# A change to a kernel

A Trainium2 kernel in Tile. Each change is traced through the code before it is run; then its result is given, and at the end why.

## The inputs

From the reference program:

~~~python
D_MODEL = 1024
BATCH = 1
SEQ = 1024
DEPTH = 1
CHUNK = 64
CONV_DIM = D_MODEL
CONV_WIDTH = 31
GLA_HEADS = 4
GLA_DK = D_MODEL // 2
GLA_DV = D_MODEL
GLA_HK = GLA_DK // GLA_HEADS
GLA_HV = GLA_DV // GLA_HEADS
GATE_RANK = 16
GATE_TAU = 16.0
N_GROUPS = 8
EXPERTS_PER_GROUP = 8
N_EXPERTS = N_GROUPS * EXPERTS_PER_GROUP
TOP_K = 2
D_EXPERT = D_MODEL // 2
MOE_BLOCK = 128
LN_EPS = 1e-5
RMS_EPS = 1e-6
DEEPNORM_ALPHA = (2.0 * DEPTH) ** 0.25
DEEPNORM_BETA = (8.0 * DEPTH) ** -0.25
IN_SPLITS = (CONV_DIM, CONV_DIM, GLA_DK, GLA_DK, GLA_DV, GLA_DV, GATE_RANK, D_MODEL, D_MODEL)
D_IN_PROJ = sum(IN_SPLITS)
kernel_name = "hybrid_conv_gla_hmoe_deepnorm"
_drawn_inputs = setup_inputs
def setup_inputs(seed: int = 0) -> dict:
    key = jax.random.key(seed)
    ks = jax.random.split(key, 26)
    L = DEPTH
    def nrm(k, shape, scale):
        return jax.random.normal(k, shape, jnp.float32) * scale
    return {
        "x": nrm(ks[0], (BATCH, SEQ, D_MODEL), 1.0),
        "w_in": nrm(ks[1], (L, D_MODEL, D_IN_PROJ), D_MODEL ** -0.5),
        "b_in": nrm(ks[2], (L, D_IN_PROJ), 0.02),
        "conv_w": nrm(ks[3], (L, CONV_WIDTH, CONV_DIM), CONV_WIDTH ** -0.5),
        "conv_b": nrm(ks[4], (L, CONV_DIM), 0.02),
        "conv_ln_g": 1.0 + nrm(ks[5], (L, CONV_DIM), 0.05),
        "conv_ln_b": nrm(ks[6], (L, CONV_DIM), 0.02),
        "w_conv_out": nrm(ks[7], (L, CONV_DIM, D_MODEL), CONV_DIM ** -0.5),
        "b_conv_out": nrm(ks[8], (L, D_MODEL), 0.02),
        "w_gate_up": nrm(ks[9], (L, GATE_RANK, GLA_DK), GATE_RANK ** -0.5),
        "b_gate_up": nrm(ks[10], (L, GLA_DK), 0.1),
        "gla_norm_g": 1.0 + nrm(ks[11], (L, GLA_HEADS, GLA_HV), 0.05),
        "w_gla_out": nrm(ks[12], (L, GLA_DV, D_MODEL), GLA_DV ** -0.5),
        "w_out": nrm(ks[13], (L, D_MODEL, D_MODEL), D_MODEL ** -0.5 * DEEPNORM_BETA),
        "b_out": nrm(ks[14], (L, D_MODEL), 0.02),
        "ln1_g": 1.0 + nrm(ks[15], (L, D_MODEL), 0.05),
        "ln1_b": nrm(ks[16], (L, D_MODEL), 0.02),
        "w_router_group": nrm(ks[17], (L, D_MODEL, N_GROUPS), D_MODEL ** -0.5),
        "b_router_group": nrm(ks[18], (L, N_GROUPS), 0.01),
        "w_router_expert": nrm(ks[19], (L, D_MODEL, N_EXPERTS), D_MODEL ** -0.5),
        "b_router_expert": nrm(ks[20], (L, N_EXPERTS), 0.01),
        "w1": nrm(ks[21], (L, N_EXPERTS, D_MODEL, D_EXPERT), D_MODEL ** -0.5),
        "w3": nrm(ks[22], (L, N_EXPERTS, D_MODEL, D_EXPERT), D_MODEL ** -0.5),
        "w2": nrm(ks[23], (L, N_EXPERTS, D_EXPERT, D_MODEL), D_EXPERT ** -0.5 * DEEPNORM_BETA),
        "ln2_g": 1.0 + nrm(ks[24], (L, D_MODEL), 0.05),
        "ln2_b": nrm(ks[25], (L, D_MODEL), 0.02),
    }
def setup_inputs(seed=0):
    import zlib
    import numpy as np
    out = dict(_drawn_inputs(seed))
    spreads = {}
    factors = {'b_in': 5.677,
     'conv_b': 6.856,
     'conv_ln_g': 4.645,
     'conv_ln_b': 8.0,
     'b_conv_out': 8.0,
     'w_gate_up': 2.948,
     'b_gate_up': 5.679,
     'gla_norm_g': 5.673,
     'b_out': 2.959,
     'b_router_group': 21.689,
     'b_router_expert': 25.761,
     'ln2_b': 2.811}
    for name, (base, spread) in spreads.items():
        noise = np.random.default_rng([zlib.crc32(name.encode()), seed]).standard_normal(out[name].shape)
        drawn = base * np.exp(spread * noise) if base else spread * noise
        out[name] = __import__('jax').numpy.asarray(drawn.astype(out[name].dtype))
    for name, factor in factors.items():
        out[name] = (out[name] * factor).astype(out[name].dtype)
    return out
~~~

## The kernel

This version passes the check below. Parts that the changes do not touch are left out, as marked.

~~~python
import math
from collections import deque
from contextlib import ExitStack
import concourse.bass as bass
import concourse.tile as tile
from concourse import mybir
from concourse._compat import with_exitstack
F32 = mybir.dt.float32
F32R = mybir.dt.float32r
BF16 = mybir.dt.bfloat16
I32 = mybir.dt.int32
AF = mybir.ActivationFunctionType
OP = mybir.AluOpType
AX = mybir.AxisListType
PSUM = bass.MemoryType.PSUM
DRAM = bass.MemoryType.DRAM
SEQ = 1024
DM = 1024
# ... lines 19 to 34 left out
PERL = 1
LAGL = 1
NSTAT = 4
TS = NSTAT // 2
# ... lines 39 to 47 left out
NT = (B32 + 32 * N32) // 128
# ... lines 49 to 51 left out
def _order():
    st = [(i, [(("s", 2 * i), 0, 64), (("s", 2 * i + 1), 64, 64)]) for i in range(TS)]
# ... lines 54 to 63 left out
ORDER = _order()
# ... lines 65 to 68 left out
def tile_block(ctx: ExitStack, tc: tile.TileContext, x, w_in, b_in, conv_w, conv_b, conv_ln_g,
# ... lines 70 to 82 left out
    CP = ctx.enter_context(tc.tile_pool(name="const", bufs=1))
    SP = ctx.enter_context(tc.tile_pool(name="slots", bufs=1))
    DP = ctx.enter_context(tc.tile_pool(name="scratch", bufs=1, space=DRAM))
    ctx.enter_context(tc.manual_schedule())
    def slot(dt, name):
        return SP.tile([128, 2048], dt, tag="slot", name=name, bufs=NS)
# ... lines 89 to 94 left out
    V = nc.vector
    A = nc.scalar
    G = nc.gpsimd
    TE = nc.tensor
# ... lines 99 to 104 left out
    x1_d = DP.tile([SEQ, DM], F32, name="x1_d")
    def dpair(t, j):
        return t[j * 256:(j + 1) * 256, :].rearrange("(c p) t -> p c t", p=128)
    ident = CP.tile([128, 128], F32, name="ident")
# ... lines 109 to 111 left out
    WP = ctxA.enter_context(tc.tile_pool(name="workA", bufs=1))
    PA = ctxA.enter_context(tc.tile_pool(name="psA", bufs=1, space=PSUM))
    ji = WP.tile([128, 128], F32, name="ji", tag="ls", bufs=2)
    G.iota(ji, pattern=[[1, 128]], base=0, channel_multiplier=-1, allow_small_or_imprecise_dtypes=True)
    V.tensor_scalar(ident, ji, 0.0, None, op0=OP.is_equal)
# ... lines 117 to 153 left out
    def run_units(units):
        n = len(units)
        for i, u in enumerate(units):
# ... lines 157 to 163 left out
            done = 0
# ... lines 165 to 176 left out
        TE.matmul(ps, sh, mh, start=first, stop=False)
        TE.matmul(ps, sh, ml, start=False, stop=False)
        TE.matmul(ps, sl, mh, start=False, stop=last)
    def tgroup(h, l, rh, rl, ct, half, evac):
        ps = PA.tile([128, 512], F32, tag="mm", name="psT", bufs=4)
# ... lines 182 to 191 left out
        ps = PA.tile([128, 2, 256], F32, tag="mm", name="psN", bufs=4)
# ... lines 193 to 269 left out
    V.tensor_scalar(ji, ji, 0.0, None, op0=OP.is_lt)
# ... lines 271 to 286 left out
        ps = PA.tile([128, 512], F32, tag="mm", name="psF", bufs=4)
# ... lines 288 to 315 left out
    def z_items(p):
# ... lines 317 to 339 left out
        def parts(i2):
            hold["hl"] = [WP.tile([128, 512], F32R, name="zt", tag="zt", bufs=2) for _ in range(2)]
# ... lines 342 to 366 left out
        def f(ps, i2):
            D = gla["D", p]
            t1 = WP.tile([128, 2, 256], F32, name="zt", tag="zt", bufs=2)
            kb = gla["b", ("k", p)]
            V.tensor_tensor(t1, ps, kb[:, None, :].to_broadcast([128, 2, 256]), op=OP.add)
            if i2 == 0:
                gla["Dh", p], gla["Dl", p] = slot(F32R, f"Dh{p}"), slot(F32R, f"Dl{p}")
            c = slice(i2 * 512, (i2 + 1) * 512)
            t1 = t1.rearrange("p a c -> p (a c)")
            V.tensor_tensor(t1, t1, D[:, c], op=OP.mult)
            A.copy(gla["Dh", p][:, c], t1)
            V.tensor_tensor(gla["Dl", p][:, c], t1, f32(gla["Dh", p][:, c]), op=OP.subtract)
            dve(512)
            dve(512)
            dve(512)
        return f
    def q_evac(p):
        def f(ps, ct, half):
            if ct == 0 and half == 0:
                gla["q", p] = slot(F32, f"q{p}")
            A.activation(pair(gla["q", p])[:, ct, half * 512:(half + 1) * 512], ps, AF.Identity,
                         bias=qb[:, 2 * p + ct:2 * p + ct + 1], scale=HK ** -0.5)
        return f
    def v_evac(h):
        def f(ps, i2):
            if i2 == 0:
                gla["v", h] = slot(F32R, f"vh{h}"), slot(F32R, f"vl{h}")
            vb = gla["b", ("v", h)]
            t1 = WP.tile([128, 512], F32, name="zt", tag="zt", bufs=2)
            V.tensor_tensor(t1.rearrange("p (a c) -> p a c", a=2), ps,
                            vb[:, None, :].to_broadcast([128, 2, 256]), op=OP.add)
            c = slice(i2 * 512, (i2 + 1) * 512)
            vh, vl = gla["v", h]
            A.copy(vh[:, c], t1)
            V.tensor_tensor(vl[:, c], t1, f32(vh[:, c]), op=OP.subtract)
            dve(512)
            dve(512)
        return f
    def head_items(h):
        p, hh = divmod(h, 2)
        st = {}
        def kv(s):
# ... lines 409 to 418 left out
            st[s] = WP.tile([128, 4, 256], F32, name="st", tag="st", bufs=2)
# ... lines 420 to 430 left out
        def oo(s):
            if s == 0:
                gla["o", h] = slot(F32, f"o{h}")
                gla["ss", h] = WP.tile([128, 8], F32, name="ss", bufs=2)
# ... lines 435 to 447 left out
        def norm():
            o, ss = gla["o", h], gla["ss", h]
# ... lines 450 to 474 left out
        def f(ps, ct, half):
            if ct == 0 and half == 0:
                cv["sg", j] = slot(F32, f"sg{j}")
            A.activation(pair(cv["sg", j])[:, ct, half * 512:(half + 1) * 512], ps, AF.Sigmoid,
                         bias=col("g", 2 * j + ct))
        return f
    def a_evac(j):
        def f(ps, ct, half):
            if ct == 0 and half == 0:
                cv["u", j] = cv["sg", j]
            s = slice(half * 512, (half + 1) * 512)
            V.scalar_tensor_tensor(pair(cv["u", j])[:, ct, s], ps, col("a", 2 * j + ct),
                                   pair(cv["sg", j])[:, ct, s], op0=OP.add, op1=OP.mult)
            dve(512)
            if half == 1:
                for t in [30] + list(range(30)):
                    taps.append(lambda t=t, ct=ct: tap(j, ct, t))
# ... lines 492 to 498 left out
            V.tensor_scalar(c, u, w, col("cb", 2 * j + ct), op0=OP.mult, op1=OP.add)
# ... lines 500 to 513 left out
        def f(ps, ct, half):
            if ct == 0 and half == 0:
                hold["t"] = slot(F32, f"{nm}{j}")
            t = pair(hold["t"])
            A.activation(t[:, ct, half * 512:(half + 1) * 512], ps, AF.Sigmoid, bias=col(nm, 2 * j + ct))
            if ct == 1 and half == 1:
                G.dma_start(out=dpair(dst, j), in_=t)
# ... lines 521 to 524 left out
        def f(ps, ct, half):
            if ct == 0 and half == 0:
                hold["o"] = slot(F32, f"or{j}")
                nc.sync.dma_start(out=pair(hold["o"]), in_=dpair(o_d, j))
            s = slice(half * 512, (half + 1) * 512)
            t = WP.tile([128, 512], F32, name="zt", tag="zt", bufs=2)
            A.activation(t, ps, AF.Silu, bias=col("r", 2 * j + ct))
            ov = pair(hold["o"])[:, ct, s]
            V.tensor_tensor(ov, ov, t, op=OP.mult)
            dve(512)
            if ct == 1 and half == 1:
                G.dma_start(out=dpair(og_d, j), in_=pair(hold["o"]))
# ... lines 537 to 571 left out
    def then(u, f):
        g = u.groups[-1]
        def last(h, l):
# ... lines 575 to 586 left out
    units += [u0, aU(0), qU(0), first(kU(0), drain_p), then(vU(0), lambda: pfill.extend(head_items(0))),
              gU(1), aU(1), then(vU(1), lambda: pfill.extend(head_items(1))),
              then(gU(2), lambda: pfill.extend(z_items(1))), aU(2), qU(1), first(kU(1), drain_p),
# ... lines 590 to 601 left out
        pfill.extend([lambda j=j, ct=ct: it(j, ct) for j in range(3) for ct in range(2)])
# ... lines 603 to 657 left out
        def f(ps, ct, half):
            s = slice(half * 512, (half + 1) * 512)
            v = pair(gt["gb", j])[:, ct, s]
            V.tensor_tensor(v, ps, v, op=OP.mult)
            dve(512)
            if ct == 1 and half == 1:
                G.dma_start(out=dpair(mg_d, j), in_=pair(gt["gb", j]))
        return f
    def yconv_evac(j):
        def f(ps, ct, half):
            if half == 0 and j % 2 == 0 and ct == 0:
                mh[j // 2] = slot(F32R, f"mh{j}")
                ml[j // 2] = slot(F32R, f"ml{j}")
            if half == 1 and j == 0 and ct == 0:
                for i in range(2, 4):
                    mh[i] = slot(F32R, f"mh{i}")
                    ml[i] = slot(F32R, f"ml{i}")
            s = slice(half * 512, (half + 1) * 512)
            if j < 2:
                gv, mv = pair(gt["ga", j])[:, ct, s], pair(gt["mg", j])[:, ct, s]
            else:
                gm = pair(gt["gm", j, ct])
                gv, mv = gm[:, 0, s], gm[:, 1, s]
            V.scalar_tensor_tensor(gv, ps, col("co", 2 * j + ct), gv, op0=OP.add, op1=OP.mult)
            V.tensor_tensor(mv, mv, gv, op=OP.add)
            k = 2 * j + ct
            if half == 0:
                parts = [(j // 2, slice(k % 4 * 512, k % 4 * 512 + 512), mv)]
            else:
                parts = [(2 + i, slice(k * 256, k * 256 + 256), mv[:, i * 256:(i + 1) * 256]) for i in range(2)]
            for i, o, v in parts:
                A.copy(mh[i][:, o], v)
                V.tensor_tensor(ml[i][:, o], v, f32(mh[i][:, o]), op=OP.subtract)
            dve(512)
            dve(512)
            dve(512)
# ... lines 694 to 729 left out
    CB = ctx.enter_context(tc.tile_pool(name="constB", bufs=1, reuse_waits="tile"))
    ctxB = ExitStack()
    WB = ctxB.enter_context(tc.tile_pool(name="workB", bufs=1, reuse_waits="tile"))
    PB = ctx.enter_context(tc.tile_pool(name="psB", bufs=1, space=PSUM, reuse_waits="tile"))
    def mmb(shape=(128, 512), name="psb"):
        return PB.tile(list(shape), F32, tag="mm", name=name, bufs=5)
    def smb(shape, name="pss"):
        return PB.tile(list(shape), F32, tag="sm", name=name, bufs=1)
# ... lines 738 to 757 left out
    G.dma_start(out=wr[:, :, 0:8], in_=w_router_group.rearrange("(k p) g -> p k g", p=128))
    G.dma_start(out=wr[:, :, 8:72], in_=w_router_expert.rearrange("(k p) g -> p k g", p=128))
    G.dma_start(out=lb[:, 0:8], in_=bcast_rows(b_router_group, 8))
    G.dma_start(out=lb[:, 8:72], in_=bcast_rows(b_router_expert, 64))
    def xt_(tt):
        return pair(x1[tt // 2])[:, tt % 2, :]
    def xb(tt):
        V.scalar_tensor_tensor(xt_(tt), xt_(tt), ALPHA, bc1[:, 0:1024], op0=OP.mult, op1=OP.add)
    def ln_stats(v):
        st6 = WB.tile([128, 2, 6], F32, name="st6", bufs=3)
        mv = WB.tile([128, 4], F32, name="mv", bufs=4)
# ... lines 769 to 777 left out
    def w_pieces(e):
        L = []
        for nm, src in (("w1", w1), ("w3", w3), ("w2", w2)):
            for i in range(2):
                L.append((nm, src, i, e))
        return L
    def load_piece(wt, pc, t=None, eng=nc.sync):
        nm, src, i, e = pc
        if t is None:
            t = slot(F32, f"{nm}_{i}")
# ... lines 788 to 795 left out
        wt.setdefault(nm, []).append(t)
    rank_reg = {}
    def expert_of(r):
        def f():
            if r not in rank_reg:
                rank_reg[r] = nc.sync.value_load(ert[0:1, r:r + 1], min_val=0, max_val=NE - 1)
            return rank_reg[r]
        return f
    order = ORDER
    queue, seen, wts_of = deque(), set(), {}
    for jobs in [order[0][1], ORDER2] + [jobs for _, jobs in order]:
        for key, so, cap in jobs:
            if key not in seen:
                seen.add(key)
                wts_of[key] = {}
                ex = key[1] if key[0] == "s" else expert_of(key[1])
                for pc in w_pieces(ex):
                    queue.append((key, pc))
    uses = {}
    for _, jobs in order:
        for key, so, cap in jobs:
            uses[key] = uses.get(key, 0) + 1
    free, known = [0], []
    def pump_w(eng=nc.sync):
        while queue and free[0] > 0 and (queue[0][0][0] == "s" or known):
            key, pc = queue.popleft()
            load_piece(wts_of[key], pc, eng=eng)
            free[0] -= 1
    mvs = {}
    st24 = WB.tile([128, 8, 2, 6], F32, name="st24")
    def part_stats(tt, u):
        V.bn_stats(st24[:, tt, u, :], xt_(tt)[:, u * 512:(u + 1) * 512])
    def fin(tt):
        xv = xt_(tt)
        mv = WB.tile([128, 4], F32, name="mv", bufs=4)
# ... lines 831 to 835 left out
        for h in range(n):
            c = slice(h * DM // n, (h + 1) * DM // n)
            V.scalar_tensor_tensor(xv[:, c], xv[:, c], mv[:, 2:3], bc2[:, c], op0=OP.mult, op1=OP.add)
        G.dma_start(out=x1_d[tt * 128:(tt + 1) * 128, :], in_=xv)
    def turn(tt):
        xv = xt_(tt)
        if tt:
            new_x1T(tt)
        xT = x1Ts[tt]
        for h in range(2):
            ps = mmb((128, 4, 128), "psx1T")
            for k in range(4):
                TE.transpose(ps[:, k, :], xv[:, (4 * h + k) * 128:(4 * h + k + 1) * 128], ident)
            if tt == 7 and h == 1:
                V.tensor_copy(xT[:, 4 * h:4 * h + 4, :], ps)
            else:
                A.copy(xT[:, 4 * h:4 * h + 4, :], ps)
    def router(tt):
        xT = x1Ts.pop(tt)
        ps = mmb(name="pslg")[:, 0:72]
        for k in range(8):
            TE.matmul(ps, xT[:, k, :], wr[:, k, :], start=(k == 0), stop=(k == 7))
        return lambda: V.tensor_tensor(lg[:, tt, :], ps, lb, op=OP.add)
    def out_mm(tt, us):
        ps = mmb(name="psmix")
        for a, u in enumerate(us):
# ... lines 862 to 866 left out
        xa = xt_(tt)[:, us[0] * 256:(us[-1] + 1) * 256]
        return lambda: V.tensor_tensor(xa, xa, ps[:, 0:256 * len(us)], op=OP.add)
    for u in range(2):
        for tt in range(8):
# ... lines 871 to 881 left out
        free[0] += (0, 4)[u]
        pump_w()
    iof = CB.tile([128, 128], F32, name="iof")
    G.iota(iof, pattern=[[1, 128]], base=0, channel_multiplier=0, allow_small_or_imprecise_dtypes=True)
    iop = CB.tile([128, 1], F32, name="iop")
    G.iota(iop, pattern=[[0, 1]], base=0, channel_multiplier=1, allow_small_or_imprecise_dtypes=True)
    rt1 = WB.tile([128, 1120], F32, name="rt1")
    jm = rt1[:, 0:128]
    V.tensor_scalar(jm, iof, iop, None, op0=OP.subtract)
    lt = rt1[:, 128:256]
    V.tensor_scalar(lt, jm, 0.0, None, op0=OP.is_gt)
    gtm = rt1[:, 256:384]
    V.tensor_scalar(gtm, jm, 0.0, None, op0=OP.is_lt)
    trib = WB.tile([128, 128], BF16, name="trib")
    V.tensor_copy(trib, lt)
    oneb = WB.tile([128, 128], BF16, name="oneb")
# ... lines 898 to 900 left out
    for c0, c1, b0, cap in RSEG:
        G.iota(btab[:, c0:c1], pattern=[[cap if c1 - c0 > 1 else 0, c1 - c0]], base=b0, channel_multiplier=0,
               allow_small_or_imprecise_dtypes=True)
        V.memset(ctab[:, c0:c1], float(cap))
    dyn = rt1[:, 512:513]
    V.tensor_scalar(dyn, iop, float(NSTAT), None, op0=OP.is_ge)
    i128 = CB.tile([128, 16], F32, name="i128")
    V.tensor_scalar(i128, iof[:, 0:16], 128.0, None, op0=OP.mult)
    vals = CB.tile([128, 8, 2, 3, 2], BF16, name="vals")
    V.memset(vals, 0.0)
    V.tensor_scalar(vals[:, :, :, 0, 0], i128[:, 0:8, None].to_broadcast([128, 8, 2]), float(SEQ), None, op0=OP.subtract)
    V.tensor_copy(vals[:, :, :, 1, 0].rearrange("p t c -> p (t c)"), iop.to_broadcast([128, 16]))
    iom = WB.tile([128, 8], F32, name="iom")
    V.tensor_scalar(iom, iof[:, 0:8], 100.0, None, op0=OP.subtract)
    io1 = jm
    V.tensor_scalar(io1, iof, 1.0, None, op0=OP.add)
    vs = CB.tile([128, 8, NSTAT, 3], BF16, name="vs")
    tix = CB.tile([128, NT], I32, name="tix")
    tw = CB.tile([128, NT], F32, name="tw")
    ttok = CB.tile([128, NT, 8], F32, name="ttok")
    for tt in range(8 + 3):
        add = out_mm(tt, [2, 3]) if tt < 8 else None
        if tt in (3, 5):
            free[0] += (4, 2)[tt // 5]
# ... lines 925 to 928 left out
        if add:
            add()
            part_stats(tt, 1)
# ... lines 932 to 944 stand in the diff
    gl = lg[:, :, 0:8]
    el = lg[:, :, 8:72]
    sm = {}
    def s8(nm):
        sm[nm] = WB.tile([128, 8], F32, name="r" + nm)
# ... lines 950 to 952 left out
    def first_max(src, mx, ix, onehot, tmp):
        V.tensor_reduce(mx, src, axis=AX.X, op=OP.max)
        V.tensor_tensor(tmp, src, b3(mx, 8), op=OP.is_equal)
        V.tensor_tensor(tmp, tmp, io8, op=OP.mult)
        V.tensor_reduce(ix, tmp, axis=AX.X, op=OP.min)
        V.tensor_tensor(onehot, io8, b3(ix, 8), op=OP.is_equal)
# ... lines 959 to 961 left out
    gs = s64(0)[:, :, :, None].to_broadcast([128, 8, 8, 8])
    V.tensor_tensor(ep, el.rearrange("p t (g e) -> p t g e", e=8), gs, op=OP.mult)
    V.tensor_reduce(s64(3), ep.rearrange("p t g e -> p t e g"), axis=AX.X, op=OP.add)
    m1, i1, m2, i2 = s8("m1"), s8("i1"), s8("m2"), s8("i2")
    first_max(s64(3), m1, i1, s64(4), s64(1))
    V.scalar_tensor_tensor(s64(5), s64(4), -1e30, s64(3), op0=OP.mult, op1=OP.add)
    first_max(s64(5), m2, i2, s64(6), s64(1))
    V.tensor_tensor(s64(7), s64(4), s64(6), op=OP.add)
    Ab = WB.tile([128, 8, 64], BF16, name="Ab")
    A1 = rta[:, 512:1024].rearrange("p (t e) -> p t e", e=64)
    A2 = rtb[:, 0:512].rearrange("p (t e) -> p t e", e=64)
    Abs = WB.tile([128, 8, NSTAT], BF16, name="Abs")
    V.tensor_tensor(Abs, s64(0)[:, :, 0:1].to_broadcast([128, 8, NSTAT]), s64(7)[:, :, 0:NSTAT], op=OP.mult)
    def by_group(o_, e_):
        V.tensor_tensor(o_.rearrange("p t (g e) -> p t g e", e=8), gs,
                        e_[:, :, None, :].to_broadcast([128, 8, 8, 8]), op=OP.mult)
    def before(ps, a, n):
        TE.matmul(ps, trib, a, start=True, stop=False, skip_group_check=True)
        for t in range(7):
            TE.matmul(ps[:, t + 1:, :], oneb, a[:, t, None, :].to_broadcast([128, 7 - t, n]), start=False, stop=(t == 6),
# ... lines 982 to 984 left out
    before(pst, Abs, NSTAT)
    sp = rt1[:, 1088:1088 + 8 * NSTAT].rearrange("p (t e) -> p t e", e=NSTAT)
    V.scalar_tensor_tensor(sp, pst, 64.0, Abs, op0=OP.is_lt, op1=OP.mult)
    V.scalar_tensor_tensor(sp, pst, 1.0, sp, op0=OP.add, op1=OP.mult)
    pms = rtm[:, 0:512 * TS].bitcast(BF16).rearrange("p (i t j) -> p i t j", i=TS, t=8)
    def static_map(i):
        for h in range(2):
            V.tensor_tensor(pms[:, i, :, h * 64:(h + 1) * 64], io1[:, None, 0:64].to_broadcast([128, 8, 64]),
                            sp[:, :, 2 * i + h, None].to_broadcast([128, 8, 64]), op=OP.is_equal)
    def token_rows(ps, ix, tok):
        V.tensor_scalar(ix, ps, float(SEQ), None, op0=OP.add)
        f = CB.tile([128, 1], F32, name="tf", bufs=2)
        V.tensor_scalar(f, ps, float(SEQ), None, op0=OP.add)
        V.tensor_scalar(tok, i128[:, 0:8], f, -1.0, op0=OP.subtract, op1=OP.mult)
    def static_ix(i):
        ps = mmb(name="psix")[:, 0:1]
# ... lines 1001 to 1003 left out
        return lambda: token_rows(ps, tix[:, i:i + 1], ttok[:, i, :])
    def static_w(i):
        ps = mmb(name="psw")[:, 0:1]
        for h in range(2):
            r = slice(h * 64, (h + 1) * 64)
            for t in range(8):
                for c in range(3):
# ... lines 1011 to 1026 stand in the diff
    first_ix.append(static_ix(1))
    ppos = mmb((128, 8, 64), "pspos")
    before(ppos, Ab, 64)
    pct = smb((128, 512), "pscnt")
    for t in range(8):
        TE.matmul(pct[:, 0:64], oneb, Ab[:, t, :], start=(t == 0), stop=(t == 7))
# ... lines 1033 to 1041 stand in the diff
    V.tensor_tensor(s64(2), gl, b3(gm, 8), op=OP.subtract)
    A.activation(s64(2), s64(2), AF.Exp)
    V.tensor_tensor(ed, m2, m1, op=OP.subtract)
    A.activation(ed, ed, AF.Exp)
# ... lines 1046 to 1054 left out
    V.scalar_tensor_tensor(keyT, cntT, 1.0, dyn[E64], op0=OP.add, op1=OP.mult)
    V.tensor_scalar(keyT, keyT, 1.0, None, op0=OP.subtract)
    c1 = rt1[E64, 640:704]
    c2 = rt1[E64, 704:768]
    V.scalar_tensor_tensor(c1, krow, keyT, gtm[E64, 0:64], op0=OP.is_equal, op1=OP.mult)
    V.scalar_tensor_tensor(c2, krow, keyT, c1, op0=OP.is_gt, op1=OP.add, accum_out=rank)
    rk = rt1[E64, 768:832]
    V.tensor_scalar(rk, iof[E64, 0:64], rank, None, op0=OP.is_equal)
    V.scalar_tensor_tensor(c1, rk, 1.0, btab[E64], op0=OP.mult, op1=OP.mult, accum_out=base_e)
    V.scalar_tensor_tensor(c2, rk, 1.0, ctab[E64], op0=OP.mult, op1=OP.mult, accum_out=cap_e)
    V.tensor_tensor(ov, cntT, cap_e, op=OP.subtract)
# ... lines 1066 to 1072 stand in the diff
    TE.matmul(prw[:, 128:192], nb.to_broadcast([64, 128]), lt[E64, 0:64], start=True, stop=True)
    TE.matmul(prw[0:1, 192:256], iop[E64], rk, start=True, stop=True)
    TE.matmul(prw[0:64, 256:257], lt[E64, 0:64], nb, start=True, stop=True)
    ert = CB.tile([1, 64], I32, name="ert")
    V.tensor_copy(ert, prw[0:1, 192:256])
    V.tensor_tensor(obi, prw[0:64, 256:257], nb, op=OP.add)
    ovb = CB.tile([64, 82], F32, name="ovb")
    V.tensor_scalar(ovb[:, 0:80], iof[E64, 0:80], obi, None, op0=OP.is_ge)
    V.tensor_copy(ovb[:, 80:81], nb)
    V.memset(ovb[:, 81:82], 1.0)
    ovt = CB.tile([1, 96], I32, name="ovt")
    V.memset(ovt, 0)
    def overflow_table():
        ps = mmb(name="psov")
# ... lines 1087 to 1089 left out
    wts = WB.tile([128, 8, 2], F32, name="wts")
    V.tensor_reduce(gw, s64(2), axis=AX.X, op=OP.add)
    V.reciprocal(gw, gw)
    V.tensor_scalar(m1, ed, 1.0, None, op0=OP.add)
# ... lines 1094 to 1096 left out
    for c in range(3):
        G.tensor_copy(vals[:, :, :, c, 1], wts)
        if c < 2:
            G.tensor_tensor(wts, wts, vals[:, :, :, c, 1], op=OP.subtract)
    known.append(True)
# ... lines 1102 to 1108 left out
    def r8(ap):
        return ap[:, None, :].to_broadcast([128, 8, 64])
# ... lines 1111 to 1113 left out
    V.tensor_tensor(se, se, ppos, op=OP.add)
    V.tensor_tensor(se, se, r8(ovr), op=OP.add)
    v2 = rt1[:, 384:384 + 24 * NSTAT].rearrange("p (t e c) -> p t e c", e=NSTAT, c=3)
    for c, a_ in ((0, A1), (1, A2)):
        V.tensor_tensor((v2, vs)[c], a_[:, :, 0:NSTAT, None].to_broadcast([128, 8, NSTAT, 3]),
                        vals[:, :, c, None, :, 1].to_broadcast([128, 8, NSTAT, 3]), op=OP.mult)
    V.tensor_tensor(vs, vs, v2, op=OP.add)
    slots = CB.tile([128, 8, 2], F32, name="slots")
    for c, a_ in ((0, A1), (1, A2)):
        V.tensor_tensor(a_, a_, se, op=OP.mult)
        V.tensor_reduce(slots[:, :, c], a_, axis=AX.X, op=OP.add)
    s16 = slots.rearrange("p t c -> p (t c)")
    hi = CB.tile([128, 16], F32, name="hi")
    lo = CB.tile([128, 16], F32, name="lo")
    V.tensor_scalar(hi, s16, -63.5, 1.0 / 128.0, op0=OP.add, op1=OP.mult)
    V.tensor_scalar(hi, hi, RND, None, op0=OP.add)
    V.tensor_scalar(hi, hi, RND, None, op0=OP.subtract)
    V.scalar_tensor_tensor(lo, hi, -128.0, s16, op0=OP.mult, op1=OP.add)
    pm = rtm[:, 0:1024].bitcast(BF16).rearrange("p (i j) -> p i j", j=128)
    def place_map(c):
        i = slice(c * 4, c * 4 + 4)
        V.tensor_tensor(pm[:, i, :], iof[:, None, :].to_broadcast([128, 4, 128]),
                        lo[:, i, None].to_broadcast([128, 4, 128]), op=OP.is_equal)
    def mark_of(base, n, buf):
        mk = buf[:, 0:16 * n].rearrange("p (i n) -> p i n", n=n)
        V.tensor_tensor(mk, base[:, None, 0:n].to_broadcast([128, 16, n]), hi[:, :, None].to_broadcast([128, 16, n]),
                        op=OP.is_equal)
        mv = buf[:, 16 * n:112 * n].rearrange("p (i n v) -> p i n v", n=n, v=6)
        V.tensor_tensor(mv, mk[:, :, :, None].to_broadcast([128, 16, n, 6]),
                        vals.rearrange("p t c v o -> p (t c) (v o)")[:, :, None, :].to_broadcast([128, 16, n, 6]),
                        op=OP.mult)
        return mv
    def pick(mv, n, ix, w, tok):
        ps = mmb(name="psval")[:, 0:2 * n]
# ... lines 1148 to 1151 left out
        d = WB.tile([128, 14], F32, name="dv")[:, 0:n]
        V.tensor_scalar(d, v[:, :, 0], float(SEQ), None, op0=OP.add)
        V.tensor_copy(ix, d)
        V.tensor_copy(w, v[:, :, 1])
        V.tensor_tensor(tok, d[:, :, None].to_broadcast([128, n, 8]), i128[:, None, 0:8].to_broadcast([128, n, 8]),
# ... lines 1157 to 1172 stand in the diff
            p1, p3 = mmb(name="psh1"), mmb(name="psh3")
# ... lines 1174 to 1200 stand in the diff
    def job_t(q):
        nbk = 4 // q["T"]
        ps = mmb((128, 4, 128), "pshT")
        for c in range(nbk):
            TE.transpose(ps[:, c, :], q["hs"][:, c * 128:(c + 1) * 128], ident)
        q["hT"] = WB.tile([128, 4, 128], F32, name="hT")
        A.copy(q["hT"][:, 0:nbk, :], ps[:, 0:nbk, :])
    def job_y(q):
        if "hT" not in q:
            job_t(q)
        T, cap, hT, w2t, so = q["T"], q["cap"], q["hT"], q["wt"]["w2"], q["so"]
        nbk = 4 // T
        n = DM // T
        s = q["s"]
        pys = [mmb(name="psy") for _ in range(2 if T == 1 else 1)]
        for f in range(4):
            j0, c = divmod(f, nbk)
            lh = hT[:, c, j0 * cap:(j0 + 1) * cap]
            w_ = w2t[f // 2][:, (f % 2) * 1024:(f % 2) * 1024 + 1024]
            if T == 1:
                for h in range(2):
                    TE.matmul(pys[h], lh, w_[:, h * 512:(h + 1) * 512], start=(f == 0), stop=(f == 3))
            else:
                for j in range(T):
                    TE.matmul(pys[0][j * cap:(j + 1) * cap, 0:n], lh, w_[:, j * n:(j + 1) * n],
                              start=(f == 0), stop=(f == 3), skip_group_check=True)
        if T == 1:
# ... lines 1228 to 1231 left out
        if "y" not in s:
            s["y"] = WB.tile([128, DM], F32, name="yv", bufs=1)
        for j in range(T):
            (V.tensor_copy if j % 2 and "same" in s and q["last"] else A.copy)(
                s["y"][so:so + cap, j * n:(j + 1) * n], pys[0][j * cap:(j + 1) * cap, 0:n])
        if "same" in s:
            if q["last"]:
                last_rows(s)
        elif q["last"]:
            begin_y(s)
            split_y(s, s["y"], 0, DM)
# ... lines 1243 to 1265 stand in the diff
        s["pT"] = pT
        V.tensor_tensor(pt, iof[:, None, :].to_broadcast([128, 8, 128]),
                        s["tok"][:, :, None].to_broadcast([128, 8, 128]), op=OP.is_equal)
        def turn_pt(h):
            ps = mmb((128, 4, 128), "psptT")
            for k in range(4):
                TE.transpose(ps[:, k, :], pt[:, 4 * h + k, :], ident)
            A.copy(pT[:, 4 * h:4 * h + 4, :], ps)
        def same():
# ... lines 1275 to 1277 left out
            s["same"] = WB.tile([128, 128], F32, name="same")
            A.activation(s["same"], ps, AF.Copy, scale=s["w"])
        todo.extend([lambda: turn_pt(0), lambda: turn_pt(1), lambda: None, same])
    def add_last(s):
        s["acc"] = [PB.tile([128, 512], F32, tag="cb", name="psacc", bufs=2) for _ in range(2)]
        def part(i):
            tt, h = divmod(i, 2)
            TE.matmul(s["acc"][h], s["pT"][:, tt, :], xt_(tt)[:, h * 512:(h + 1) * 512], start=(tt == 0), stop=False)
            if h == 1:
                ln2_stats(tt)
        todo.extend([lambda i=i: part(i) for i in range(16)])
    def last_rows(s):
        y = s["y"]
        mv = WB.tile([128, 4], F32, name="mv", bufs=4)
        st6 = WB.tile([128, 2, 6], F32, name="st6", bufs=3)
        for h in range(2):
            yh = y[:, h * 512:(h + 1) * 512]
            TE.matmul(s["acc"][h], s["same"], yh, start=False, stop=True)
            V.bn_stats(st6[:, h, :], s["acc"][h])
        V.bn_aggr(mv[:, 0:2], st6.rearrange("p a b -> p (a b)"))
        A.activation(mv[:, 2:3], mv[:, 1:2], AF.Sqrt, bias=epsln)
        for h in range(2):
            c = slice(h * 512, (h + 1) * 512)
            V.scalar_tensor_tensor(y[:, c], s["acc"][h], mv[:, 0:1], bc3[:, c], op0=OP.subtract, op1=OP.mult)
        V.reciprocal(mv[:, 2:3], mv[:, 2:3])
        V.scalar_tensor_tensor(y, y, mv[:, 2:3], bc3[:, 1024:2048], op0=OP.mult, op1=OP.add)
        G.indirect_dma_start(out=out[:, :], out_offset=bass.IndirectOffsetOnAxis(ap=s["ix"], axis=0),
                             in_=y, in_offset=None, bounds_check=SEQ - 1, oob_is_err=False)
    ln = {}
    def ln2_stats(tt):
        if tt == 0:
            ln["mv"] = WB.tile([128, 8, 2], F32, name="mv8")
            ln["r"] = WB.tile([128, 8], F32, name="rs8")
        st6 = WB.tile([128, 2, 6], F32, name="st6", bufs=3)
        for i in range(2):
            V.bn_stats(st6[:, i, :], xt_(tt)[:, i * 512:(i + 1) * 512])
        V.bn_aggr(ln["mv"][:, tt, :], st6.rearrange("p a b -> p (a b)"))
        V.scalar_tensor_tensor(xt_(tt), xt_(tt), ln["mv"][:, tt, 0:1], bc3[:, 0:1024], op0=OP.subtract, op1=OP.mult)
    def ln2_rstd():
        A.activation(ln["r"], ln["mv"][:, :, 1], AF.Sqrt, bias=epsln)
        V.reciprocal(ln["r"], ln["r"])
    def ln2_apply(tt):
# ... lines 1320 to 1329 stand in the diff
    pend = None
    def release(n):
        free[0] += n
        pump_w()
    def finish(q):
        job_y(q)
# ... lines 1336 to 1342 stand in the diff
        def __missing__(self, nm):
            for pc in w_pieces(self.e):
                if pc[0] == nm:
                    load_piece(self, pc, self.tiles[pc[2]])
            return self[nm]
    def overflow():
        wtl = [slot(F32, f"wo{i}") for i in range(2)]
        ovi = CB.tile([128, 1], F32, name="ovi")
        V.memset(ovi, float(NT))
        nblk = nc.values_load(ovt[0:1, 0:1], min_val=0, max_val=80)
        with tc.If(nblk > 0):
            with tc.For_i(0, nblk, 1) as it:
                ev = nc.sync.value_load(ovt[0:1, bass.ds(it + 1, 1)], min_val=0, max_val=NE - 1)
                wt = OnUse(lambda: ev, wtl)
                oix = WB.tile([128, 1], I32, name="oix")
# ... lines 1358 to 1373 stand in the diff
                A.activation(xt_(t), xt_(t), AF.Copy, scale=ALPHA)
        if oi == 1:
            tb = WB.tile([128, NT], F32, name="tb")
            V.tensor_scalar(tb, iof[:, 0:NT], float(TS), None, op0=OP.add)
            cuts = (0, 14, NT - TS)
            mvs_ = {}
            def dyn_map(i):
                a, b = cuts[i:i + 2]
                mvs_[i] = mark_of(tb[:, a:b], b - a, rtm[:, 1024:2048].bitcast(BF16))
            def dyn_pick(i):
# ... lines 1384 to 1390 stand in the diff
            bc3 = slot(F32, "bc3")
            G.dma_start(out=bc3[0:1, 0:1024], in_=bass.AP(tensor=ln2_g.tensor, offset=ln2_g.offset, ap=[[0, 1], [1, 1024]]))
            G.dma_start(out=bc3[0:1, 1024:2048], in_=bass.AP(tensor=ln2_b.tensor, offset=ln2_b.offset, ap=[[0, 1], [1, 1024]]))
            begin_last(st[ti])
            def spread(c):
                ps = mmb(name="psbc")
# ... lines 1397 to 1403 stand in the diff
            if oi == len(order) - 1:
                if ji_ == 3:
# ... lines 1406 to 1411 stand in the diff
                    add_last(st[ti])
                    todo.extend([lambda c=c: spread(c) for c in range(2, 4)])
# ... lines 1414 to 1421 stand in the diff
                overflow()
                release(3)
            if oi == len(order) - 1 and ji_ == 1:
                while todo:
                    todo.popleft()()
                ln2_rstd()
                rest = deque(range(8))
                for _ in range(4):
                    todo.extend([lambda: ln2_apply(rest.popleft())] + [lambda: None] * 1)
            if oi == len(order) - 1 and ji_ == 2:
                while todo:
# ... lines 1433 to 1440 stand in the diff
_INS = ["x", "w_in", "b_in", "conv_w", "conv_b", "conv_ln_g", "conv_ln_b", "w_conv_out", "b_conv_out",
        "w_gate_up", "b_gate_up", "gla_norm_g", "w_gla_out", "w_out", "b_out", "ln1_g", "ln1_b",
        "w_router_group", "b_router_group", "w_router_expert", "b_router_expert", "w1", "w3", "w2",
        "ln2_g", "ln2_b"]
_OUTS = [((1, SEQ, DM), "float32")]
def kernel(**inputs):
# ... lines 1447 to 1451 left out
    for name in _INS:
        a = _np.ascontiguousarray(inputs[name])
        arrays[f"in_{name}_dram"] = a
        args.append(nc.dram_tensor(f"in_{name}_dram", a.shape, mybir.dt.from_np(a.dtype), kind="ExternalInput").ap())
    for i, (shape, dtype) in enumerate(_OUTS):
        import numpy
        dt = mybir.dt.from_np(numpy.dtype(dtype))
        args.append(nc.dram_tensor(f"out_{i}_dram", shape, dt, kind="ExternalOutput").ap())
# ... lines 1460 to 1463 left out
~~~

## The check

Each version is built for the chip and then run in the instruction-level simulator with its race detector on. The run must end, and the outputs must be finite and agree with the reference within bounds. A version can fail by a data race, a semaphore race, a deadlock, NaN or inf, wrong values, a read of memory that it has not written, or a refusal by the build. The simulator fills memory that was never written with NaN and refuses most reads of bytes that still belong to an earlier tile. Tile gives a tile its slot at its first write; tiles of one tag take their slots in the order in which the code first writes them, while other ready work may be reordered; a deadlock over slots is found when the kernel is built.

## Change 1, to the kernel above

~~~diff
--- before.py
+++ after.py
@@ -932,13 +932,12 @@
             fin(tt)
         if late:
             late()
-    free[0] += 5
+    free[0] += 4
     pump_w()
     rta, rtb = [WB.tile([128, 1024], F32, name="rt2", tag="x1T", bufs=2) for _ in range(2)]
     rtm = slot(F32, "rtm")
-    xgp = CB.tile([128, 2, DM], F32, name="xgp")
-    for i in range(2):
-        G.memset(xgp[:, i, :], 0.0)
+    xgp = CB.tile([128, DM], F32, name="xgp")
+    G.memset(xgp, 0.0)
     def b3(ap, n):
         return ap[:, :, None].to_broadcast([128, 8, n])
     io8 = iom[:, None, :].to_broadcast([128, 8, 8])
@@ -1011,16 +1010,16 @@
                     TE.matmul(ps[r], pms[:, i, t, r], vs[:, t, 2 * i + h, c:c + 1], start=(t + c == 0),
                               stop=(t + c == 9), skip_group_check=True)
         V.tensor_copy(tw[:, i:i + 1], ps)
-    def gather(i2, ix):
-        G.indirect_dma_start(out=xgp[:, i2, :], out_offset=None, in_=x1_d[:, :],
+    def gather(ix):
+        G.indirect_dma_start(out=xgp, out_offset=None, in_=x1_d[:, :],
                              in_offset=bass.IndirectOffsetOnAxis(ap=ix, axis=0),
                              bounds_check=SEQ - 1, oob_is_err=False)
-    def make_xt(xg, xT, copy=V.tensor_copy):
+    def make_xt(xT):
         for h in range(2):
             ps = mmb((128, 4, 128), "psxT")
             for k in range(4):
-                TE.transpose(ps[:, k, :], xg[:, (4 * h + k) * 128:(4 * h + k + 1) * 128], ident)
-            copy(xT[:, 4 * h:4 * h + 4, :], ps)
+                TE.transpose(ps[:, k, :], xgp[:, (4 * h + k) * 128:(4 * h + k + 1) * 128], ident)
+            A.copy(xT[:, 4 * h:4 * h + 4, :], ps)
     static_map(0)
     first_ix = [static_ix(0)]
     static_map(1)
@@ -1033,9 +1032,8 @@
     for t in range(8):
         TE.matmul(pct[0:64, 64:65], Ab[:, t, :], oneb[:, 0:1], start=(t == 0), stop=(t == 7))
     first_ix[0]()
-    gather(0, tix[:, 0:1])
+    gather(tix[:, 0:1])
     first_ix[1]()
-    gather(1, tix[:, 1:2])
     free[0] += 2
     pump_w(G)
     ed = s8("ed")
@@ -1066,7 +1064,8 @@
     V.tensor_scalar(ov, ov, 0.0, None, op0=OP.max)
     V.tensor_scalar(c1[:, 0:16], i128[E64], ov, None, op0=OP.is_lt)
     V.tensor_reduce(nb, c1[:, 0:16], axis=AX.X, op=OP.add)
-    make_xt(xgp[:, 0, :], rtm[:, 1024:2048].rearrange("p (k t) -> p k t", k=8), A.copy)
+    make_xt(rtm[:, 1024:2048].rearrange("p (k t) -> p k t", k=8))
+    gather(tix[:, 1:2])
     prw = smb((128, 512), "psrow")
     TE.matmul(prw[:, 0:64], base_e.to_broadcast([64, 128]), ident[E64, 0:64], start=True, stop=True)
     TE.matmul(prw[:, 64:128], cap_e.to_broadcast([64, 128]), ident[E64, 0:64], start=True, stop=True)
@@ -1157,16 +1156,18 @@
                         op=OP.subtract)
     ctxB.close()
     WB = ctx.enter_context(tc.tile_pool(name="workC", bufs=1, reuse_waits="tile"))
-    xTp = WB.tile([128, 8, 128], F32, name="xTp")
-    def rows_of(ix, w, tok, i2):
-        return {"tok": tok, "w": w, "ix": ix, "xg": xgp[:, i2, :], "xT": xTp}
-    def prep(ix, w, tok, i2):
-        G.memset(xgp[:, i2, :], 0.0)
-        gather(i2, ix)
-        return rows_of(ix, w, tok, i2)
-    def prep_t(ti, i2):
-        return prep(tix[:, ti:ti + 1], tw[:, ti:ti + 1], ttok[:, ti, :], i2)
-    def job_h(s, so, cap, wt, before=None, done=None, upto=16):
+    def rows_of(ix, w, tok, ti=None):
+        return {"tok": tok, "w": w, "ix": ix, "ti": ti}
+    def prep(ix, w, tok, ti=None):
+        G.memset(xgp, 0.0)
+        gather(ix)
+        return rows_of(ix, w, tok, ti)
+    def prep_t(ti):
+        return prep(tix[:, ti:ti + 1], tw[:, ti:ti + 1], ttok[:, ti, :], ti)
+    def turn_rows(s):
+        s["xT"] = WB.tile([128, 8, 128], F32, name="xTp", bufs=2)
+        make_xt(s["xT"])
+    def job_h(s, so, cap, wt, before=None, done=None, upto=16, nblk=0, after=None):
         T = 128 // cap
         n = DE // T
         if T == 1:
@@ -1174,27 +1175,47 @@
         else:
             ps = mmb(name="psh")
             p1, p3 = ps[:, 0:n], ps[:, n:2 * n]
-        lag = (3 if T == 1 else 4) if fresh else LAGL if "acc" in s else 1
+        whole = T == 1
+        lag = 3 if fresh else 1
         fresh.clear()
+        y_at = 8 if whole or nblk > 1 or after else 11
         for i, (p_, nm) in enumerate(((p1, "w1"), (p3, "w3"))):
             w_ = wt[nm]
             for k in range(8):
-                if before and 8 * i + k == 4:
+                step = 8 * i + k
+                if step == 4 and before and whole:
                     job_t(before)
-                if before and 8 * i + k == 8:
+                if step == 8:
+                    if before and not whole:
+                        if nblk:
+                            cq.popleft()()
+                        job_t(before)
+                        for _ in range(nblk - 1):
+                            cq.popleft()()
+                    elif whole:
+                        for _ in range(nblk - 8):
+                            cq.popleft()()
+                    if after:
+                        after()
+                if step == y_at and before:
+                    if whole and before["last"]:
+                        while cq:
+                            cq.popleft()()
                     finish(before)
-                    lag = 8 * i + k + (3 if T == 1 else 4) if fresh else lag
+                    lag = step + 3 if fresh else lag
                     fresh.clear()
-                for _ in range(PERL if "acc" in s else 1):
-                    if todo and 8 * i + k >= lag:
+                if step >= lag:
+                    if todo:
                         todo.popleft()()
+                    elif whole and cq:
+                        cq.popleft()()
                 for j in range(T):
                     TE.matmul(p_[j * cap:(j + 1) * cap, :], s["xT"][:, k, so:so + cap],
                                    w_[k // 4][:, (k % 4) * 512 + j * n:(k % 4) * 512 + (j + 1) * n],
                                    start=(k == 0), stop=(k == 7), skip_group_check=True)
-                if done and k % 4 == 3 and 8 * i + k < upto:
+                if done and k % 4 == 3 and step < upto:
                     done()
-        hs = WB.tile([128, 512], F32, name="hs", bufs=2)
+        hs = WB.tile([128, 512], F32, name="hs")
         A.activation(hs[:, 0:n], p1, AF.Silu)
         V.tensor_tensor(hs[:, 0:n], hs[:, 0:n], p3, op=OP.mult)
         return {"hs": hs, "T": T, "cap": cap, "wt": wt, "s": s, "so": so}
@@ -1243,23 +1264,38 @@
     def begin_y(s):
         while todo:
             todo.popleft()()
+        while cq:
+            cq.popleft()()
         s["hl"] = slot(F32R, "yhl")
-        slot_rows(s)
-    def slot_rows(s):
-        s["pt"] = WB.tile([128, 8, 128], F32R, name="pt", bufs=1)
-        V.tensor_tensor(s["pt"], iof[:, None, :].to_broadcast([128, 8, 128]),
-                        s["tok"][:, :, None].to_broadcast([128, 8, 128]), op=OP.is_equal)
     def split_y(s, y, c, n):
         hi = s["hl"][:, c:c + n]
         A.activation(hi, y, AF.Copy, scale=s["w"])
         V.scalar_tensor_tensor(s["hl"][:, 1024 + c:1024 + c + n], y, s["w"], f32(hi), op0=OP.mult, op1=OP.subtract)
-    def combine(s, tt, h):
-        ps = PB.tile([128, 512], F32, tag="cb", name="pscb", bufs=2)
-        for i in range(2):
-            TE.matmul(ps, s["pt"][:, tt, :], s["hl"][:, i * 1024 + h * 512:i * 1024 + (h + 1) * 512],
-                      start=(i == 0), stop=(i == 1))
-        xa = xt_(tt)[:, h * 512:(h + 1) * 512]
-        V.tensor_tensor(xa, xa, ps, op=OP.add)
+    def combine(ss):
+        ss = sorted(ss, key=lambda s: s["ti"] or 0)
+        n = len(ss)
+        pts = {}
+        def mark(tt):
+            if n == 2:
+                lo_, hi_ = ss[0]["ti"], ss[1]["ti"]
+                tk = ttok[:, lo_:hi_ + 1:hi_ - lo_, tt]
+            else:
+                tk = ss[0]["tok"][:, tt:tt + 1]
+            pts[tt] = WB.tile([128, 2, 128], F32R, name="pt", bufs=4)
+            V.tensor_tensor(pts[tt][:, 0:n, :], iof[:, None, :].to_broadcast([128, n, 128]),
+                            tk[:, :, None].to_broadcast([128, n, 128]), op=OP.is_equal)
+        def group(tt, h):
+            ps = PB.tile([128, 512], F32, tag="cb", name="pscb", bufs=2)
+            for a, s in enumerate(ss):
+                for i in range(2):
+                    TE.matmul(ps, pts[tt][:, a, :], s["hl"][:, i * 1024 + h * 512:i * 1024 + (h + 1) * 512],
+                              start=(a + i == 0), stop=(a == n - 1 and i == 1))
+            if h == 0 and tt < 7:
+                mark(tt + 1)
+            xa = xt_(tt)[:, h * 512:(h + 1) * 512]
+            V.tensor_tensor(xa, xa, ps, op=OP.add)
+        mark(0)
+        return [lambda tt=tt, h=h: group(tt, h) for tt in range(8) for h in range(2)]
     def begin_last(s):
         both = slot(F32, "ptT").rearrange("p (a k t) -> p a k t", a=2, k=8)
         pT, pt = both[:, 0], both[:, 1]
@@ -1320,10 +1356,15 @@
         xv = xt_(tt)
         V.scalar_tensor_tensor(xv, xv, ln["r"][:, tt:tt + 1], bc3[:, 1024:2048], op0=OP.mult, op1=OP.add)
         nc.sync.dma_start(out=out[tt * 128:(tt + 1) * 128, :], in_=xv)
-    def combines(s):
-        fresh.append(1)
-        todo.extend([lambda tt=tt, h=h: combine(s, tt, h) for tt in range(8) for h in range(2)])
-    st, todo, fresh = {}, deque(), []
+    st, todo, cq, fresh, two = {}, deque(), deque(), [], []
+    behind = [0]
+    def combines(s, oi):
+        two.append(s)
+        if oi in (0, len(order) - 2) or len(two) == 2:
+            fresh.append(1)
+            behind[0] = oi
+            cq.extend(combine(two))
+            two.clear()
     for i in range(TS):
         st[i] = rows_of(tix[:, i:i + 1], tw[:, i:i + 1], ttok[:, i, :], i)
     st[0]["xT"] = rtm[:, 1024:2048].rearrange("p (k t) -> p k t", k=8)
@@ -1336,7 +1377,7 @@
         if q["final"]:
             release(2)
         if q["last"]:
-            combines(q["s"])
+            combines(q["s"], q["oi"])
     class OnUse(dict):
         def __init__(self, e, tiles):
             self.e, self.tiles = e, tiles
@@ -1358,16 +1399,15 @@
                 ow = WB.tile([128, 1], F32, name="ow")
                 otok = WB.tile([128, 1, 8], F32, name="otok")
                 pick(mark_of(ovi, 1, WB.tile([128, 112], BF16, name="obuf")), 1, oix, ow, otok)
-                s = prep(oix, ow, otok[:, 0, :], 0)
-                make_xt(s["xg"], s["xT"])
+                s = prep(oix, ow, otok[:, 0, :])
+                turn_rows(s)
                 job_y(job_h(s, 0, 128, wt))
-                combines(s)
-                while todo:
-                    todo.popleft()()
+                for f in combine([s]):
+                    f()
                 V.tensor_scalar(ovi, ovi, 1.0, None, op0=OP.add)
     for oi, (ti, jobs) in enumerate(order):
-        if oi:
-            make_xt(st[ti]["xg"], st[ti]["xT"])
+        if oi in (1, 2):
+            turn_rows(st[ti])
         if oi == 0:
             todo.extend([lambda: None] * 16 + [lambda: static_w(0), lambda: static_w(1), overflow_table] + [lambda c=c: place_map(c) for c in range(4)])
             for t in range(8):
@@ -1384,7 +1424,7 @@
                 a, b = cuts[i] + TS, cuts[i + 1] + TS
                 pick(mvs_[i], b - a, tix[:, a:b], tw[:, a:b], ttok[:, a:b])
             def dyn_prep():
-                st[order[2][0]] = prep_t(order[2][0], 0)
+                st[order[2][0]] = prep_t(order[2][0])
             dyn_map(0)
             todo.extend([lambda: dyn_pick(0), lambda: dyn_map(1), lambda: dyn_pick(1), dyn_prep])
         if oi == len(order) - 1:
@@ -1397,7 +1437,13 @@
                 c = slice(c * 512, (c + 1) * 512)
                 TE.matmul(ps, ident[0:1, 0:1].to_broadcast([1, 128]), bc3[0:1, c], start=True, stop=True)
                 A.copy(bc3[:, c], ps)
-        nx = order[oi + 2][0] if oi + 2 < len(order) else None
+        nx = [order[oi + i][0] if oi + i < len(order) else None for i in (1, 2)]
+        def next_rows():
+            turn_rows(st[nx[0]])
+            if nx[1] is not None:
+                st[nx[1]] = prep_t(nx[1])
+        if oi == 2:
+            st[nx[0]] = prep_t(nx[0])
         for ji_, (key, so, cap) in enumerate(jobs):
             if oi == len(order) - 2 and ji_ == len(jobs) - 1:
                 free[0] -= 2
@@ -1406,6 +1452,8 @@
                     finish(pend)
                     pend = None
                 if ji_ == 1:
+                    while cq:
+                        cq.popleft()()
                     while todo:
                         todo.popleft()()
                     todo.extend([lambda c=c: spread(c) for c in range(2)])
@@ -1414,8 +1462,12 @@
             uses[key] -= 1
             final = uses[key] == 0
             held = oi == 0 and ji_ == 1
-            q = job_h(st[ti], so, cap, wts_of[key], pend, (lambda: release(1)) if final else None, 4 if held else 16)
-            q["final"], q["last"] = final, ji_ == len(jobs) - 1
+            left = max(1, len(jobs) - ji_ + 1) if oi == behind[0] + 1 else 1
+            nblk = -(-len(cq) // left)
+            after = next_rows if oi >= 2 and ji_ == len(jobs) - 1 and nx[0] is not None else None
+            q = job_h(st[ti], so, cap, wts_of[key], pend, (lambda: release(1)) if final else None, 4 if held else 16,
+                      nblk, after)
+            q["final"], q["last"], q["oi"] = final, ji_ == len(jobs) - 1, oi
             if held:
                 while todo:
                     todo.popleft()()
@@ -1433,8 +1485,6 @@
                     todo.popleft()()
                 while rest:
                     ln2_apply(rest.popleft())
-            if ji_ == 0 and nx is not None and oi > 0:
-                st[nx] = prep_t(nx, oi % 2)
             pend = q
         st.pop(ti)
     job_y(pend)
~~~

### Trace

1. Inventory, in diff order.
- `free[0] += 4` instead of 5: one less weight piece in tag "slot". `xgp` shrinks from [128,2,DM] to [128,DM] with one memset.
- `gather(ix)` and `make_xt(xT)` use the single `xgp`; evacuation is always on ScalarE.
- The tile-1 gather moves behind tile 0's transposes.
- `rows_of`, `prep` and `prep_t` carry `ti`. `turn_rows` takes `xTp` from a tag of 2 buffers.
- `job_h` gains `nblk`, `after` and pops of `cq`; `hs` drops to 1 buffer.
- `combine` takes one or two tiles, with `pt` as [128,2,128] in 4 buffers and "cb" PSUM in 2.
- `combines` pairs tiles. Overflow uses the shared `xgp`. The main loop gets `next_rows`, the `oi == 2` prep, and a drain of `cq` at the last tile.

2. Who fills `xgp` for each tile? Tile 0: memset, `gather(tix[:, 0:1])`, then `make_xt(rtm...)`. Next comes `gather(tix[:, 1:2])`, a write after the transposes' reads, which Tile orders. There is no second memset, so an out-of-range slot keeps a tile-0 row. Those bytes are finite, the slot's weight is 0, and its `tok` comes from an index equal to SEQ, matching no `iof` value in `pt`. No NaN or false contribution follows.

3. Middle tiles. At oi=1 `turn_rows(st[1])` reads tile 1's rows. `dyn_prep`, queued later, refills `xgp` with order[2]. `begin_y` for tile 0, during oi=1 job 0, empties `todo`, so `st[order[2][0]]` exists before oi=2. At oi=2 `turn_rows` reads it, then `prep_t(nx[0])` loads order[3]. In the last job of oi=2, `next_rows` turns order[3] and gathers order[4]. The last job of oi=3 turns order[4] and gathers order[5]. At oi=len-2, `nx[1]` is None and only the turn occurs. Every xT is written before its first read under the same name. Two `xTp` buffers suffice: the current one is still read after step 8, and the next takes the other.

4. Does anything else write `xgp` while it holds a prefetched tile? `overflow()` follows the `held` drain, at oi=0, ji_=1. At that point `xgp` holds tile 1, gathered before the loop and not turned until oi=1. Inside the loop `prep(oix, ...)` runs `G.memset(xgp, 0.0)` and `gather(ix)`. The old code used half 0 and left tile 1 in half 1. Now an executed iteration leaves overflow rows in `xgp`, and `turn_rows(st[1])` would compute static experts 2 and 3 on the wrong tokens: finite wrong values. Tile would order all accesses, so it is no race.

5. Is the body executed? It stands under `with tc.If(nblk > 0)`, with `nblk` from `ovt`. A static expert needs more than 64 assignments, or a ranked expert more than its `RSEG` capacity. There are 2048 assignments over 64 experts, 32 on average. Router logits have spread near 1; scaled group and expert biases have spread near 0.22 and 0.26. Loads beyond 64 are plausible for a few ranked experts, whose large capacities may be 128. `RSEG` and the capacity counts are left out, so whether overflow is nonzero cannot be settled here. The hazard stays conditional.

6. Slots. `begin_y` drains `cq` before `slot(F32R, "yhl")`. With tile 1 waiting in `two`, tile 2 allocates the second; `combines` then queues the pair and clears `two`. Tile 3 drains that pair first. Peak is 2 instead of 1, paid for by the `free` credit going from 5 to 4. At oi=len-2 the flush takes one or two tiles. `free[0] -= 2` still reserves `bc3` and `ptT`. No slot cycle appears.

7. Can `cq.popleft()` meet an empty queue? For a narrow job, `nblk` is ceil(len/left), at most len; no pop from `cq` precedes step 8. There it pops one, then `nblk-1`. For a whole job with len 16 and lag 1, steps 1 to 7 pop at most 7, leaving 9, and `nblk - 8` pops at most 8. With lag 3 fewer precede. It is safe. If `nblk` is 0, `range(-1)` pops nothing.

8. `combine` trips. `mark(0)` runs at creation; `group(0,0)` reads `pts[0]` and marks 1; `group(6,0)` marks 7; `group(7,0)` marks none. For a pair, `ttok[:, lo_:hi_+1:hi_-lo_, tt]` gives exactly two columns, in the order sorted by `ti`, the same order as `a`. PSUM: start at a+i=0, stop at a=n-1,i=1, four matmuls of 512 fp32 in one bank. The order in which a pair is added alters rounding only. The add of `ps` on VectorE has one PSUM input. At most two or three `pt` tiles live against 4 buffers.

9. PSUM "mm" has 5 buffers. At step 8 a whole job holds p1; the turn uses psxT banks that are evacuated at once. p3 is first written afterwards. With `pys` two more are needed at most, so it fits.

10. `hs` with one buffer: `job_t(before)` reads the old `hs` at step 4 or 8, ahead of the new write after step 15. At the last tile's job 3, `finish(pend)` precedes it too. SBUF: xgp falls 4 KiB, `xTp` rises 4, `hs` falls 2, `pt` is equal; no growth.

11. End: tile len-2 finishes inside last-tile job 0 and fills `cq`; at ji_=1 `while cq` empties it before `add_last` reads `xt_`. The "cb" accumulators therefore start after all combines.

12. Weighing. The only fault found is the overflow iteration clobbering tile 1's rows in `xgp`, met only when `nblk > 0`. The base capacities look sized to hold normal loads, so the branch is more likely skipped. The riskiest access otherwise is `turn_rows(st[1])`, closed by `gather(tix[:, 1:2])` after tile 0's turn. The forecast is a pass, with wrong values as the alternative.

Verdict before the run: it passes the check (chance of passing: 66 in 100).

### Result

The version deadlocked.

~~~text
DeadlockException: Deadlock detected!
Tile hs_8298 (needed by I-8177, BassTileConditionalBlock from kernel.py::1394) is waiting for a slot of tag 'hs' (without tag= or offset=, a tile's tag is its name) of pool 'workC' (bufs=1); all of that tag's slots are held by hs_8156.
If the tiles on a line above must be live at the same time, raise bufs= for their tag or give some of them another tag.
  line 1510, in kernel: with tile.TileContext(nc) as tc:
~~~

## Trying a fix

The message says that hs_8298, needed by conditional block I-8177, waits for the single buffer of tag 'hs' in 'workC', held by hs_8156. The block is `overflow()`, which runs at oi=0, ji_=1. The `job_h` call just before it has written tile 0's second `hs`; its transposes wait until oi=1, job 0, where `job_t(before)` runs. Inside the block, `job_h(s, 0, 128, wt)` has to write another `hs`. So the later reader stands behind the block, and the block behind that reader. Changing `hs` from `bufs=2` to one buffer set this off; step 10 counted only successive main jobs. Two buffers are needed. The shared `xgp` has the same slip, as step 4 found: an overflow iteration replaces tile 1's waiting rows, so they must be gathered again afterwards.

~~~diff
--- before.py
+++ after.py
@@ -1216,5 +1216,5 @@
                 if done and k % 4 == 3 and step < upto:
                     done()
-        hs = WB.tile([128, 512], F32, name="hs")
+        hs = WB.tile([128, 512], F32, name="hs", bufs=2)
         A.activation(hs[:, 0:n], p1, AF.Silu)
         V.tensor_tensor(hs[:, 0:n], hs[:, 0:n], p3, op=OP.mult)
@@ -1406,4 +1406,5 @@
                     f()
                 V.tensor_scalar(ovi, ovi, 1.0, None, op0=OP.add)
+            gather(tix[:, 1:2])
     for oi, (ti, jobs) in enumerate(order):
         if oi in (1, 2):
~~~

With two buffers the block writes its own `hs` while tile 0's stays live. The 2 KiB returned bring the printed sizes level with the base: `xgp` down 4, `xTp` up 4, `pt` equal. The new gather stands inside the If after the loop, so `turn_rows(st[1])` is ordered behind it and gets tile 1's rows; out-of-range rows stay finite with zero weight. What remains is a hidden deadlock over tag "slot", where two `yhl` tiles now overlap and NS is not printed. A pass is likely. Chance of passing: 77 in 100.

The patched version passed the check.

The run confirms that the build finishes with two `hs` buffers and that the patched version passes the check; it was not run on a chip. The patch cures the deadlock and gives up the 2 KiB saved on `hs`. By reading, a separate tag for the overflow job's `hs` would also do, but that was not run. The added `gather(tix[:, 1:2])` was not tested alone, and the result does not show whether an overflow iteration ran.

## Why change 1 failed

An `If` block is scheduled as one unit, and a tile keeps its slot until its last reader is done. So a tag needs a slot for every tile that is live across the block, plus at least as many as the block itself has live at one time. For `hs` this follows from the slot message together with the order in the code, where `overflow()` precedes `pend = q`. The kernel before change 1 had the same call and was protected by `bufs=2` on `hs`.

On a chip. The build stops while the instructions are being ordered, so no program exists and nothing reaches a chip.

The trace in hindsight. Step 10 is wrong. It checked `hs` with one buffer only against "`job_t(before)` reads the old `hs`" and the last tile's job 3. It took every `job_h` to receive the pending job as `before`, but `job_y(job_h(s, 0, 128, wt))` passes none.

Steps 5 and 12 weighed whether overflow happens at run time. For slots that is irrelevant, because the block is scheduled whatever `nblk` turns out to be.

Step 4's suspicion holds by reading. In the patched version the rows of tile 1 are gathered again after the loop, inside the `If`.

To carry over. When a tag's `bufs` is cut, list every call of the allocating function, including those inside a `tc.If` body, and ask which earlier tile of that tag still has a reader after the block. The count must hold even where the branch may never be taken.
